# A change to a kernel

A Trainium2 kernel in raw Bass. Each change is traced through the code before it is run; then its result is given, and at the end why.

## The inputs

From the reference program:

~~~python
D_MODEL = 2048
BATCH = 1
SEQ = 256
DEPTH = 1
HEAD_DIM = 128
N_SB_HEADS = 8
N_DSA_HEADS = 8
N_IDX_HEADS = 16
IDX_DIM = 64
ROPE_THETA = 500000.0
ROPE_DIM = HEAD_DIM // 4
IDX_ROPE_DIM = IDX_DIM // 4
MAX_TOPK = 256
D_FF = 5632
CONV_WIDTH = 3
Q_BLOCK = 128
EPS = 1e-6
SB_W = N_SB_HEADS * HEAD_DIM
DSA_W = N_DSA_HEADS * HEAD_DIM
IDX_QW = N_IDX_HEADS * IDX_DIM
IN_SPLITS = (SB_W, SB_W, SB_W, DSA_W, DSA_W, DSA_W, IDX_QW, IDX_DIM, N_IDX_HEADS, D_MODEL, D_MODEL)
IN_COLS = sum(IN_SPLITS)
IN_OFFSETS = tuple(int(v) for v in np.cumsum(IN_SPLITS)[:-1])
kernel_name = "hybrid_stickbreak_dsa_convffn"
_drawn_inputs = setup_inputs
def setup_inputs(seed: int = 0) -> dict:
    key = jax.random.key(seed)
    ks = jax.random.split(key, 13)
    f32 = jnp.float32
    x = jax.random.normal(ks[0], (BATCH, SEQ, D_MODEL), f32)
    positions = jnp.broadcast_to(jnp.arange(SEQ, dtype=jnp.int32), (BATCH, SEQ))
    attn_norm_g = 1.0 + 0.02 * jax.random.normal(ks[1], (D_MODEL,), f32)
    w_in = jax.random.normal(ks[2], (D_MODEL, IN_COLS), f32) * D_MODEL ** -0.5
    q_norm_g = 1.0 + 0.02 * jax.random.normal(ks[3], (HEAD_DIM,), f32)
    k_norm_g = 1.0 + 0.02 * jax.random.normal(ks[4], (HEAD_DIM,), f32)
    w_branch = jax.random.normal(ks[5], (SB_W + DSA_W, D_MODEL), f32) * SB_W ** -0.5
    w_out = jax.random.normal(ks[6], (D_MODEL, D_MODEL), f32) * D_MODEL ** -0.5
    ffn_norm_g = 1.0 + 0.02 * jax.random.normal(ks[7], (D_MODEL,), f32)
    w_up = jax.random.normal(ks[8], (D_MODEL, 2 * D_FF), f32) * D_MODEL ** -0.5
    conv_w = jax.random.normal(ks[9], (CONV_WIDTH, 2 * D_FF), f32) * CONV_WIDTH ** -0.5
    conv_b = 0.01 * jax.random.normal(ks[10], (2 * D_FF,), f32)
    w_down = jax.random.normal(ks[11], (D_FF, D_MODEL), f32) * D_FF ** -0.5
    return {"x": x, "positions": positions, "attn_norm_g": attn_norm_g, "w_in": w_in,
            "q_norm_g": q_norm_g, "k_norm_g": k_norm_g, "w_branch": w_branch, "w_out": w_out,
            "ffn_norm_g": ffn_norm_g, "w_up": w_up, "conv_w": conv_w, "conv_b": conv_b,
            "w_down": w_down}
def setup_inputs(seed=0):
    import zlib
    import numpy as np
    out = dict(_drawn_inputs(seed))
    spreads = {}
    factors = {'attn_norm_g': 3.152, 'q_norm_g': 8.0, 'k_norm_g': 8.0, 'ffn_norm_g': 3.947, 'conv_b': 8.0}
    for name, (base, spread) in spreads.items():
        noise = np.random.default_rng([zlib.crc32(name.encode()), seed]).standard_normal(out[name].shape)
        drawn = base * np.exp(spread * noise) if base else spread * noise
        out[name] = __import__('jax').numpy.asarray(drawn.astype(out[name].dtype))
    for name, factor in factors.items():
        out[name] = (out[name] * factor).astype(out[name].dtype)
    return out
~~~

## The kernel

This version passes the check below. Parts that the changes do not touch are left out, as marked.

~~~python
import math
from collections import namedtuple
import numpy as np
import concourse.bass as bass
from concourse import mybir
from contextlib import ExitStack
def hybrid_layer(nc, x, positions, attn_norm_g, w_in, q_norm_g, k_norm_g, w_branch, w_out,
                 ffn_norm_g, w_up, conv_w, conv_b, w_down, out):
    f32 = mybir.dt.float32
    f32r = mybir.dt.float32r
    i32 = mybir.dt.int32
    ACT = mybir.ActivationFunctionType
# ... lines 13 to 16 left out
    S, D = x.shape[1], x.shape[2]
# ... lines 18 to 43 left out
    Step = namedtuple("Step", "m pair made chunk raw")
    S_BLOCKS = range(2, NB)
# ... lines 46 to 59 left out
    def block_steps(orders, chunk, raw):
        table = []
        for b, order in orders.items():
            for kind, pair in order:
                made = pair if kind == "summed" else None
                table.append(Step(b, pair, made, chunk, raw + 2 * len(table)))
                chunk += 2 if made is None else 4
# ... lines 67 to 78 left out
    PART = {s.chunk + k: (s, k) for s in ROW_STEPS + OUT_STEPS
            for k in range(2 if s.made is None else 4)}
    ROW_S = [s for s in ROW_STEPS + OUT_STEPS if s.made is not None]
# ... lines 82 to 101 left out
    ROW_JOINS = 8 * len(S_BLOCKS)
# ... lines 103 to 114 left out
    def down_steps():
# ... lines 116 to 124 left out
        table, chunk = [], C_DOWN
        for i, (m, pair, made) in enumerate(first + second):
            table.append(Step(m, pair, made, chunk, 2 * i))
            chunk += 2 if made is None else 4
# ... lines 129 to 139 left out
    S_LIST = [s for s in STEPS if s.made is not None]
# ... lines 141 to 158 left out
    with ctx:
# ... lines 160 to 292 left out
        def stage(step):
            return int(step.m in OUT_BLOCKS)
# ... lines 295 to 327 left out
        xT_lo = sem("xT_lo")
# ... lines 329 to 334 left out
        row_joined = sem("row_joined")
# ... lines 336 to 427 left out
        down_full = sem("down_full")
# ... lines 429 to 454 left out
        def _(sp):
# ... lines 456 to 477 left out
            def load_step(step, w, col):
                for k in range(2):
                    q = step.raw + k
                    slot, old = ROW_SLOT[q], ROW_BEFORE[q]
                    if old is not None:
                        was = (ROW_STEPS + OUT_STEPS)[old // 2]
                        wait_alone(sp, lo_done, was.chunk + old % 2 + 1)
                        if was.made is not None:
                            wait_alone(sp, (sum13_done, sum4_done)[old % 2],
                                       ROW_S.index(was) + 1)
                    elif slot < SLOTS:
                        wait_alone(sp, lo_done, (ROWS_AT[2], C_OUT)[stage(step)] - SLOTS + slot + 1)
                    elif stage(step):
                        wait_alone(sp, sig_done, 8 * 4)
                    kt = 2 * step.pair + k
                    load(slot, raw_s[stage(step)][slot][:, :],
# ... lines 494 to 507 left out
            for i, step in enumerate(STEPS):
                for k in range(2):
# ... lines 510 to 515 left out
                    else:
                        was = STEPS[old // 2]
                        wait_alone(sp, lo_done, was.chunk + old % 2 + 1)
                        if was.made is not None:
# ... lines 520 to 537 left out
        def _(act):
# ... lines 539 to 589 left out
            def chunk_hi(c):
# ... lines 591 to 594 left out
                if step.made is None or k < 2:
                    q = step.raw + k
                    src = raw_s[stage(step)][ROW_SLOT[q]]
                    act.wait_ge(w_landed[ROW_SLOT[q]], 16 * ROW_TURN[q])
                elif k == 2:
                    src = ssum13[stage(step)]
                    act.wait_ge(sum13_done, ROW_S.index(step) + 1)
                else:
                    src = ssum24[stage(step)]
                    act.wait_ge(sum2_done, ROW_S.index(step) + 1)
                    act.wait_ge(sum4_done, ROW_S.index(step) + 1)
                width = GRP if step.made is not None and k == 0 else 2 * GRP
# ... lines 607 to 678 left out
            def block_out(c):
                for b, end in BLOCK_END.items():
                    last = FAR_LAST[b]
                    if c == last + 4:
                        act.wait_ge(w_used, last + 1)
                        if b > 2:
                            act.wait_ge(row_joined, 8 * (b - 2))
# ... lines 686 to 730 left out
            act.wait_ge(row_joined, 8 * 2)
# ... lines 732 to 804 left out
            def square(n):
                m, h, t = n // 4, n // 2 % 2, n % 2
                act.wait_ge(row_joined, ROW_JOINS + 12 * (m + 1))
# ... lines 808 to 911 left out
            for i, step in enumerate(STEPS):
                if step.made is None:
# ... lines 914 to 922 left out
        def _(dve):
# ... lines 924 to 940 left out
                for t in range(TH):
                    dve.tensor_scalar(diag[:, t, :], ident[:, :], rstd2[:, t:t + 1], None,
                                      ALU.mult).then_inc(diag_done, 1)
            def transposed_lo(dst, gain, k, kts, bank=B):
                for kt in kts:
                    dve.wait_ge(xT_hi, k * KT + kt + 1)
                    dve.scalar_tensor_tensor(
                        dst[:, kt, S:2 * S], bank[kt % 4][:, 0:S],
                        params[:, gain + kt:gain + kt + 1], dst[:, kt, 0:S].bitcast(f32),
                        ALU.mult, ALU.subtract).then_inc(xT_lo, 1)
            prime(dve, score_add, taken_done, sb_done, ds_done)
            steps = [0]
            def then(instruction):
                steps[0] += 1
                instruction.then_inc(trig_step, 1)
                dve.wait_ge(trig_step, steps[0])
            def angles():
                dve.wait_ge(pos_in, 16 * TH)
                dve.wait_ge(freq_set, HALF)
                then(dve.tensor_copy(pos_f[:, :], pos_i[:, :]))
                for q in range(2):
                    for t in range(TH):
                        then(dve.tensor_scalar(ang[:, q, t, :], freq[:, :], pos_f[:, t:t + 1], None,
                                               ALU.mult))
                for q in range(2):
                    then(dve.tensor_scalar(turn[:, q, :, :], ang[:, q, :, :], 1.0 / (2 * math.pi),
                                           0.25 * q, ALU.mult, ALU.add))
                then(dve.tensor_scalar(turn[:, :, :, :], turn[:, :, :, :], ROUND, None, ALU.add))
                then(dve.tensor_scalar(turn[:, :, :, :], turn[:, :, :, :], -ROUND, None, ALU.add))
                def flat(t):
                    return t[:, :, :, :].rearrange("p a b c -> p (a b c)")
                for piece in (TWO_PI_A, TWO_PI_B, TWO_PI_C):
                    then(dve.scalar_tensor_tensor(flat(ang), flat(turn), -piece, flat(ang),
                                                  ALU.mult, ALU.add))
                then(dve.tensor_scalar(ang[:, 1, :, :], ang[:, 1, :, :], math.pi / 2, None,
                                       ALU.add))
                dve.tensor_scalar(flat(ang), flat(ang), SIN_MAX, -SIN_MAX, ALU.min, ALU.max)\
                    .then_inc(angle_done, 1)
            dve.wait_ge(params_done, 1)
            for c in range(C_ROWS):
                if c == C_ROWS - 1:
                    split(c, width=TAIL_CK * TAIL)
                transposed_lo(hT, 0, 0, range(TAIL_CK * c, TAIL_CK * (c + 1)))
                if c < C_ROWS - 1:
                    split(c, width=TAIL_CK * TAIL)
            for c in range(C_ROWS, C_ROWS + AHEAD):
                split(c)
            dve.wait_ge(tailT_half, 1)
            dve.tensor_tensor(tailT[0:TAIL, :], A[2][0:TAIL, 0:S], tailT[0:TAIL, :], ALU.add)\
                .then_inc(tailT_done, 1)
            def tables():
                dve.wait_ge(sin_done, 1)
                for r in range(4):
                    for e in range(2):
                        dve.tensor_copy(cos_d[:, r, e * HALF:(e + 1) * HALF], trig[:, 1, r % 2, :])\
                            .then_inc(cos_set, 1)
                        dve.tensor_scalar(sin_d[:, r, e * HALF:(e + 1) * HALF],
                                          trig[:, 0, r % 2, :], (-1.0, 1.0)[e], None, ALU.mult)\
                            .then_inc(cos_set, 1)
                for e in range(2):
                    cols = slice(e * IHALF, (e + 1) * IHALF)
                    dve.tensor_copy(cos_i[:, :, cols], trig[:, 1, :, 0:HALF:2])\
                        .then_inc(cos_set, 1)
                    dve.tensor_scalar(sin_i[:, :, cols], trig[:, 0, :, 0:HALF:2],
                                      (-1.0, 1.0)[e], None, ALU.mult).then_inc(cos_set, 1)
            halves = ((0, 0, P), (1, P, KEYS))
            def chunk_lo(c):
                if c not in PART:
                    split(c)
                    return
                (step, k), s = PART[c], c % SLOTS
                if step.made is None or k < 2:
                    src = raw_s[stage(step)][ROW_SLOT[step.raw + k]]
                else:
                    src = (ssum13, ssum24)[k - 2][stage(step)]
                width = GRP if step.made is not None and k == 0 else 2 * GRP
                dve.wait_ge(hi_done, c + 1)
                dve.tensor_tensor(lo[s][:, 0:width], src[:, 0:width],
                                  hi[s][:, 0:width].bitcast(f32), ALU.subtract)\
                    .then_inc(lo_done, 1)
# ... lines 1021 to 1027 stand in the diff
                        for q in (step.raw, step.raw + 1):
                            dve.wait_ge(w_landed[ROW_SLOT[q]], 16 * ROW_TURN[q])
                        if n:
                            dve.wait_ge(lo_done, ROW_S[n - 1].chunk + 3)
                        dve.wait_ge(left_done, 2 * stage(step) + 2)
                        dve.tensor_tensor(s13[:, 0:GRP], b1[:, 0:GRP], b1[:, GRP:2 * GRP], ALU.add)
                        dve.tensor_tensor(s13[:, GRP:2 * GRP], b1[:, GRP:2 * GRP],
                                          b2[:, GRP:2 * GRP], ALU.add).then_inc(sum13_done, 1)
                    if c == second_at:
                        dve.wait_ge(sum13_done, n + 1)
                        if n:
                            dve.wait_ge(lo_done, ROW_S[n - 1].chunk + 4)
                        dve.tensor_tensor(s24[:, 0:GRP], s13[:, 0:GRP], b2[:, GRP:2 * GRP],
                                          ALU.add).then_inc(sum2_done, 1)
                        dve.wait_ge(sum2_done, n + 1)
                        dve.tensor_tensor(s24[:, GRP:2 * GRP], s24[:, 0:GRP], b2[:, 0:GRP],
                                          ALU.add).then_inc(sum4_done, 1)
            def sums_whole(i):
                a = left_pairs(i).bitcast(f32)
                if i < 2:
                    dve.wait_ge(xT_lo, KT)
                else:
                    dve.wait_ge(mT_done, 4 * (i - 1))
                dve.tensor_tensor(whole_s[i // 2][:, 0:left_count(i), :, :], a[:, :, :, 0, :],
                                  a[:, :, :, 1, :], ALU.add).then_inc(whole_done, 1)
            def sums_diff(i):
                f, d = [x_[i // 2][:, 0:left_count(i)] for x_ in (whole_s, left_sraw)]
                if i:
                    dve.wait_ge(left_done, i)
                dve.wait_ge(whole_done, i + 1)
                dve.tensor_tensor(d[:, :, 0, :], f[:, :, 0, P:S], f[:, :, 1, P:S], ALU.subtract)\
                    .then_inc(left1_raw, 1)
                dve.tensor_tensor(d[:, :, 2, :], f[:, :, 0, 0:P], f[:, :, 0, P:S], ALU.subtract)
            def sums_rest(i):
                f, d = [x_[i // 2][:, 0:left_count(i)] for x_ in (whole_s, left_sraw)]
                dve.wait_ge(left1_raw, i + 1)
                dve.tensor_tensor(d[:, :, 1, :], d[:, :, 0, :], f[:, :, 0, 0:P], ALU.subtract)\
                    .then_inc(left2_raw, 1)
                dve.wait_ge(left2_raw, i + 1)
                dve.tensor_tensor(d[:, :, 3, :], d[:, :, 1, :], f[:, :, 1, 0:P], ALU.add)\
                    .then_inc(left4_raw, 1)
            def sums_lo(i):
                at_, n = 2 * (i % 2), left_count(i)
                left = left_s[i // 2]
                dve.wait_ge(left_hi, i + 1)
                dve.tensor_tensor(left[:, at_:at_ + n, :, 1, :], left_sraw[i // 2][:, 0:n, :, :],
                                  left[:, at_:at_ + n, :, 0, :].bitcast(f32), ALU.subtract)\
                    .then_inc(left_done, 1)
            def first_block(i):
                if i == 0:
                    dve.wait_ge(const_sel, 2)
                    mean_squares(0, 2)
                if i == 2:
                    rms_diagonal(0)
                if i == 3:
                    angles()
                if i == 4:
                    dve.wait_ge(tok_done, TH)
                    dve.tensor_scalar(wix[:, :, :], tail[:, :, ID:TAIL], IDX_SCALE, None,
                                      ALU.mult).then_inc(wix_done, 1)
                if i == 6:
                    tables()
                if i == 7:
                    sums_whole(0)
                if i == 8:
                    sums_diff(0)
                if i == 9:
                    sums_rest(0)
                if i == 11:
                    sums_lo(0)
                if i == 12:
                    dve.wait_ge(ikT_hi, 2)
                    for h in range(2):
                        rows = slice(h * ID, (h + 1) * ID)
                        dve.tensor_tensor(ikT_lo[rows, h, :], B[0][rows, 0:S],
                                          ikT[rows, h, :].bitcast(f32), ALU.subtract)\
                            .then_inc(ikT_done, 1)
                if i == 12:
                    sums_whole(1)
                if i == 13:
# ... lines 1108 to 1131 left out
            def join(b, i):
                n = b - 2
                one_, five, two, three = far_out[b]
                def into_tok(o, term):
# ... lines 1136 to 1138 left out
                    dve.scalar_tensor_tensor(cols, term[:, :], rstd2[:, t:t + 1], cols,
                                             ALU.mult, ALU.add).then_inc(row_joined, 1)
                if i == 0:
                    dve.wait_ge(far_copied, 4 * n + 4)
                    dve.tensor_tensor(two[:, :], two[:, :], one_[:, :], ALU.add)\
                        .then_inc(row_joined, 1)
                if i == 1:
                    dve.wait_ge(row_joined, 8 * n + 1)
                    dve.tensor_tensor(three[:, :], three[:, :], two[:, :], ALU.add)\
                        .then_inc(row_joined, 1)
                if i == 2:
                    dve.wait_ge(row_joined, 8 * n + 2)
                    dve.tensor_tensor(two[:, :], five[:, :], two[:, :], ALU.subtract)\
                        .then_inc(row_joined, 1)
                if i == 3:
                    dve.wait_ge(row_joined, 8 * n + 3)
                    dve.tensor_tensor(five[:, :], five[:, :], three[:, :], ALU.subtract)\
                        .then_inc(row_joined, 1)
# ... lines 1157 to 1160 left out
                if i == 6:
                    dve.wait_ge(row_joined, 8 * n + 4)
# ... lines 1163 to 1305 left out
            def out_add(m, o, term):
                t, h = o // 2, o % 2
                cols = y[:, t, (2 * m + h) * GRP:(2 * m + h + 1) * GRP]
                dve.tensor_tensor(cols, cols, term, ALU.add).then_inc(row_joined, 1)
            def out_sums(m, n):
                one_, five, two, three = far_out[NB + m]
                before = ROW_JOINS + 12 * m
                if n == 0:
                    dve.wait_ge(far_copied, 4 * (3 + m) + 4)
                    dve.tensor_tensor(two[:, :], two[:, :], one_[:, :], ALU.add)\
                        .then_inc(row_joined, 1)
                    dve.wait_ge(row_joined, before + 1)
                    dve.tensor_tensor(three[:, :], three[:, :], two[:, :], ALU.add)\
                        .then_inc(row_joined, 1)
                if n == 1:
                    dve.wait_ge(x_again, 16 * 4 * (m + 1))
                    dve.wait_ge(row_joined, before + 2)
                    out_add(m, 0, one_[:, :])
                    out_add(m, 2, three[:, :])
                if n == 2:
                    dve.tensor_tensor(two[:, :], five[:, :], two[:, :], ALU.subtract)\
                        .then_inc(row_joined, 1)
                    dve.tensor_tensor(five[:, :], five[:, :], three[:, :], ALU.subtract)\
                        .then_inc(row_joined, 1)
                if n == 3:
                    dve.wait_ge(row_joined, before + 6)
                    out_add(m, 1, two[:, :])
                    out_add(m, 3, five[:, :])
            def out_near(o):
                dve.wait_ge(near_copied, o + 1)
                dve.wait_ge(row_joined, ROW_JOINS + 8)
                out_add(0, o, near_out[o][:, :])
            for c in range(C_OUT + AHEAD, C_UP + AHEAD):
# ... lines 1339 to 1355 left out
                if c == C_UP + 2:
                    dve.wait_ge(row_joined, ROW_JOINS + 20)
# ... lines 1358 to 1541 left out
            for i, step in enumerate(STEPS):
                if step.made is None:
                    after = STEPS[i + 1] if i + 1 < len(STEPS) else None
                    down_plain(i, step, after if after is not None and after.made is not None
# ... lines 1546 to 1568 left out
        def _(pool):
# ... lines 1570 to 1714 left out
            for m, used in enumerate((C_OUT + 4, OUT_AT[1] + 2)):
                if m:
                    pool.wait_ge(row_joined, ROW_JOINS + 3)
# ... lines 1718 to 1760 left out
        def _(pe):
# ... lines 1762 to 1799 left out
            def transposes(k, kts, src, bank=B):
                for kt in kts:
                    if kt >= 4:
                        pe.wait_ge(xT_lo, k * KT + kt - 3)
                    for t in range(TH):
                        i = pe.transpose(bank[kt % 4][:, t * P:(t + 1) * P],
                                         src[:, t, kt * P:(kt + 1) * P], ident[:, :])
                    i.then_inc(xT_full, 1)
# ... lines 1808 to 1929 left out
            def src_part(step, kt, t):
                src = (hT, mT)[stage(step)]
                return src[:, kt, t * P:(t + 1) * P], src[:, kt, S + t * P:S + (t + 1) * P]
            def rows_plain(step, last):
                for k in range(2):
# ... lines 1935 to 1937 left out
                    if stage(step):
# ... lines 1939 to 1946 left out
                    if step is OUT_STEPS[-2] and k == 1:
                        pe.wait_ge(far_copied, S_COPIES)
                        pe.wait_ge(row_joined, ROW_JOINS + 12)
                        transposes(1, range(4), y, A)
            def rows_summed(step, end):
                b, c, k = step.m, step.chunk, step.pair
                near, far = NEAR[b], FAR[b]
                left = left_s[stage(step)]
                s1, s2, s3, s4 = [(left[:, step.made, j, 0, :], left[:, step.made, j, 1, :])
# ... lines 1956 to 1960 left out
                pe.wait_ge(left_done, 2 * stage(step) + step.made // 2 + 1)
# ... lines 1962 to 1968 left out
            for step in ROW_STEPS:
                if step.made is None:
# ... lines 1971 to 1998 left out
            with pe.Fori(0, NH) as h:
                def free_gate(ct):
                    pe.wait_ge(col_done, 16 + 4 * h - 4 + ct + 1)
                for j in range(CPG):
                    cols_chunk(C_GATES + CPG * h + j + 1, j % SLOTS, hT,
                               range(CK * j, CK * (j + 1)), A, j == 0, j == CPG - 1,
                               free_gate, col_full)
                    if j == 0:
                        pe.wait_ge(staged_qk, 3 * h + 3)
                        pe.wait_ge(qkT_done, 8)
                        mm(B[0][:, 0:S], sb_k[:, 0:P], sb_q[:, :], True, True)
                        mm(B[0][:, S:KEYS], sb_k[:, P:S], sb_q[:, P:S], False, True)\
                            .then_inc(z_full, 1)
                        mm(B[1][:, 0:P], ds_qk[:, 0:P], ds_qk[:, S:S + P], True, True)
                        mm(B[1][:, P:KEYS], ds_qk[:, P:S], ds_qk[:, S:2 * S], True, True)\
                            .then_inc(logit_full, 1)
                    if j == 4:
                        pe.wait_ge(neg_set, 2)
                        pe.wait_ge(stay_lo_done, h + 1)
                        for part_ in (stay_hi, stay_lo):
                            mm(B[0][:, 0:KEYS], neg_tri_r[:, :], part_[:, :], False, True)
                        for part_ in (stay_hi, stay_lo):
                            i = mm(B[0][:, P:S], neg_one_r[:, :], part_[:, S:KEYS], False, True)
                        i.then_inc(suffix_full, 1)
                        pe.wait_ge(prob_done, 2 * h + 2)
                        pe.wait_ge(ds_done, 1 + h)
                        for k in range(3):
                            i = pe.transpose(B[3][:, k * P:(k + 1) * P],
                                             prob[:, k * P:(k + 1) * P], ident[:, :])
                        i.then_inc(probT_full, 1)
                for bank, v, w, full, ready, done in (
                        (B[2], sb_v, stick, sb_full, stick_done, sb_done),
                        (B[3], ds_v, probT, ds_full, probT_done, None)):
                        pe.wait_ge(ready, h + 1)
                        if done is not None:
                            pe.wait_ge(done, 1 + h)
                        pe.wait_ge(staged_v, 2 * h + 2)
                        mm(bank[:, 0:S], v[:, 0, :], w[:, 0:S], True, True)
                        mm(bank[:, P:S], v[:, 1, :], w[:, S:KEYS], False, True).then_inc(full, 1)
            def branch_body(n):
                first_group = isinstance(n, int)
                def free_sb(ct):
                    pe.wait_ge(col_done, 48 + 4 * n - 4 + ct + 1)
                def free_ds(ct):
                    if not first_group:
                        pe.wait_ge(bcol_done, 4 * n - 4 + ct + 1)
                for j in range(CPG):
                    if first_group and j < 4:
                        pe.wait_ge(sb_done, 1 + CK * (j + 1))
                    if first_group and j == 4:
                        pe.wait_ge(ds_done, 1 + NH)
                    cols_chunk(C_BRANCH + CPG * n + j + 1, j % SLOTS, oT,
                               range(CK * j, CK * (j + 1)), (A, B)[j // 4], j % 4 == 0,
                               j % 4 == 3, (free_sb, free_ds)[j // 4],
                               (col_full, bcol_full)[j // 4])
            branch_body(0)
            with pe.Fori(1, 4) as n:
                branch_body(n)
            for step in OUT_STEPS:
                if step.made is None:
                    rows_plain(step, step.pair == KT // 2 - 1)
                else:
                    rows_summed(step, step.chunk == FAR_LAST[step.m])
            def up_body(n):
                first_pair = isinstance(n, int)
                def free_a(ct):
                    if first_pair:
                        pe.wait_ge(xT_lo, KT + ct + 1)
                    else:
                        pe.wait_ge(col_done, 64 + 4 * n - 4 + ct + 1)
                def free_b(ct):
                    if first_pair:
                        pe.wait_ge(rms_done, 2)
                    else:
                        pe.wait_ge(bcol_done, 16 + 4 * n - 4 + ct + 1)
                for b in range(2):
                    for j in range(CPG):
                        if first_pair and b == 0:
                            pe.wait_ge(xT_lo, KT + CK * (j + 1))
                        cols_chunk(C_UP + b * CPG + 2 * CPG * n + j + 1, j % SLOTS, h2T,
# ... lines 2079 to 2087 stand in the diff
            with pe.Fori(1, NU) as n:
                up_body(n)
            touched = set()
            def down_product(m, bank, c, half, xh, xl, last=False):
                o = banks.index(bank)
                first = (m, o) not in touched
                touched.add((m, o))
                if first and m == 0:
                    if o < 4:
                        pe.wait_ge(col_done, 64 + 4 * NU)
                    else:
                        pe.wait_ge(bcol_done, 16 + 4 * NU)
                elif first:
                    pe.wait_ge(y_summed, summed(0, ("11p2", "12v3", "21q4", "22e8", "11p1",
                                                    "22v5", "u2", "u3")[o]))
                    if o == 4:
                        pe.wait_ge(far_copied, S_COPIES + 1)
                cols = slice(half * GRP, (half + 1) * GRP)
                wh, wl = hi[c % SLOTS][:, cols], lo[c % SLOTS][:, cols]
                mm(bank[:, :], xh, wh, first, False)
                mm(bank[:, :], xl, wh, False, False)
                return mm(bank[:, :], xh, wl, False, last)
            def ff_part(kt, t):
                return ffT[:, kt, t * P:(t + 1) * P], ffT[:, kt, S + t * P:S + (t + 1) * P]
            def down_plain(step, last):
                for k in range(2):
                    c, kt = step.chunk + k, 2 * step.pair + k
                    end = last and k == 1
                    pe.wait_ge(lo_done, c + 1)
                    if step.m == 0:
                        pe.wait_ge(ffT_done, kt + 1)
                    for t in range(TH):
                        for h in range(2):
                            i = down_product(step.m, DIRECT[step.m][2 * t + h], c, h, *ff_part(kt, t), end)
                            if end and (t, h) != (1, 1):
                                i.then_inc(down_full, 1)
                    i.then_inc(w_used, 1)
            def down_summed(step):
                m, c, k, end = step.m, step.chunk, step.pair, step is S_LAST[step.m]
                near, far = DIRECT[m], PARTIAL[m]
                batch, at_ = divmod(step.made, 2)
                s2, s3, s4 = [(leftb[batch][:, at_, j, 0, :], leftb[batch][:, at_, j, 1, :])
                              for j in range(3)]
                pe.wait_ge(lo_done, c + 1)
                down_product(m, far[0], c, 0, *ff_part(2 * k, 0), end).then_inc(w_used, 1)
                pe.wait_ge(lo_done, c + 2)
                down_product(m, near[0], c + 1, 0, *ff_part(2 * k + 1, 0))
                pe.wait_ge(left_done, S_BATCHES + 2 * batch + 2)
                down_product(m, near[1], c + 1, 1, *s4).then_inc(w_used, 1)
                pe.wait_ge(lo_done, c + 3)
                down_product(m, far[1], c + 2, 0, *ff_part(2 * k, 1), end)
                down_product(m, far[3], c + 2, 1, *s3, end).then_inc(w_used, 1)
                pe.wait_ge(lo_done, c + 4)
                down_product(m, far[2], c + 3, 0, *s2, end)
                down_product(m, near[2], c + 3, 1, *ff_part(2 * k + 1, 1)).then_inc(w_used, 1)
            for i, step in enumerate(STEPS):
                if step.made is None:
                    down_plain(step, i in (PAIRS - 1, 2 * PAIRS - 1))
                else:
                    down_summed(step)
_INS = ["x", "positions", "attn_norm_g", "w_in", "q_norm_g", "k_norm_g", "w_branch", "w_out",
        "ffn_norm_g", "w_up", "conv_w", "conv_b", "w_down"]
def kernel(**inputs):
    import concourse.bacc as bacc
    from concourse.bass_utils import run_bass_kernel_spmd
    nc = bacc.Bacc("TRN2", target_bir_lowering=False, num_devices=1)
    arrays, args = {}, []
    for name in _INS:
        a = np.ascontiguousarray(inputs[name])
        arrays[f"in_{name}"] = a
        args.append(nc.dram_tensor(f"in_{name}", a.shape, mybir.dt.from_np(a.dtype),
                                   kind="ExternalInput").ap())
    shape = inputs["x"].shape
    out = nc.dram_tensor("out", shape, mybir.dt.float32, kind="ExternalOutput").ap()
    hybrid_layer(nc, *args, out)
    r = run_bass_kernel_spmd(nc, [arrays], core_ids=[0])
    return r.results[0]["out"]
~~~

## The check

Each version is built for the chip and then run in the instruction-level simulator with its race detector on. The run must end, and the outputs must be finite and agree with the reference within bounds. A version can fail by a data race, a semaphore race, a deadlock, NaN or inf, wrong values, a read of memory that it has not written, or a refusal by the build. The simulator fills memory that was never written with NaN and refuses most reads of bytes that still belong to an earlier tile.

## Change 1, to the kernel above

~~~diff
--- before.py
+++ after.py
@@ -1021,7 +1021,8 @@
             def weight_sums(c):
                 for n, step in enumerate(ROW_S):
                     first_at = step.chunk - (1 if stage(step) else 2)
-                    second_at = step.chunk - (0 if stage(step) else 1)
+                    second_at = step.chunk + (1 if stage(step) and step.made == 1
+                                              else 0 if stage(step) else -1)
                     b1, b2 = [raw_s[stage(step)][ROW_SLOT[step.raw + k]] for k in range(2)]
                     s13, s24 = ssum13[stage(step)], ssum24[stage(step)]
                     if c == first_at:
@@ -2079,9 +2080,9 @@
                                    range(CK * j, CK * (j + 1)), (A, B)[b], j == 0,
                                    j == CPG - 1, (free_a, free_b)[b],
                                    (col_full, bcol_full)[b])
-                        if first_pair and b == 0 and j < 6:
-                            pe.wait_ge(row_joined, ROW_JOINS + (22 if j == 0 else 24))
-                            transposes(1, [4 + 2 * j, 5 + 2 * j], y)
+                        if first_pair and b == 0 and j in (0, 2, 4):
+                            pe.wait_ge(row_joined, ROW_JOINS + 24)
+                            transposes(1, range(4 + 2 * j, 8 + 2 * j), y)
                         if first_pair and b == 0 and j == 6:
                             spread_rms(1)
             up_body(0)
~~~

### Trace

1. Hunk by hunk.
   - Hunk 1: in `weight_sums`, `second_at` for output-stage steps with `made == 1` moves from `step.chunk` to `step.chunk + 1`. Other output steps keep +0 and row steps keep -1. It touches `ssum24`, `sum2_done` and `sum4_done`.
   - Hunk 2: in `up_body(0)`, b == 0, six pairs of transposes at j = 0..5 become groups of four at j = 0, 2, 4. The first wait rises from ROW_JOINS + 22 to + 24. It touches `y`, banks `B[0..3]`, `xT_full`, `xT_lo` and `row_joined`.

2. Hunk 1, values. Let a `made == 1` step start at chunk C. First sum is at C-1, second now at C+1. Is `s24` ready for its readers? ACT reads it at k == 3, chunk C+3, behind `act.wait_ge(sum2_done, ROW_S.index(step) + 1)` and the same wait on `sum4_done`. VectorE reads it in `chunk_lo(C+3)`, behind `hi_done` C+4, which follows those ACT waits. Both consumers remain later than C+1, so there is no stale read.

3. Do counts stay in ROW_S order? A summed step uses four chunks, so the next one starts at C+4 or later; its first sum is at C+3 or later and its second at C+4 or later. Thus the n-th increment still belongs to step n. Writing `s24` still waits for `lo_done` at the previous step's chunk + 4, which is at most C. That is already behind in VectorE's queue.

4. Can a raw slot be overwritten while the later sum reads `b2`? Slot reuse in `load_step` waits `(sum13_done, sum4_done)[old % 2]`; the second row waits `sum4_done`, signalled by the instruction after the `b2[:, GRP:2 * GRP]` read, itself behind `wait_ge(sum2_done, n + 1)`. The overwrite is held. `s13` is overwritten only by step n+1 at C+3 or later, after this same queue has passed its `sum2_done` wait.

5. Can the move form a cycle? Before the sum at C+1, VectorE needs `hi_done` up to chunk C+1. ACT's hi for C and C+1 reads raw rows, and of the sums C+2 needs only `sum13_done`, issued at C-1. None needs the moved sum. A join waiting on `far_copied` could matter if it stood before the sum at C+1 while its ACT copy stood after hi of C+3. `OUT_AT` and the loop placing those joins are left out, so that remains an unseen residue.

6. Hunk 2, coverage. j = 0 gives kt 4..7, j = 2 gives 8..11, j = 4 gives 12..15: the same twelve, same order, one `xT_full` each. Originally j = 0..5 gave 4,5 / 6,7 / 8,9 / 10,11 / 12,13 / 14,15. None is issued later than before, so `xT_full` consumers gain no delay by order.

7. Is the bank free? kt 4..7 write `B[0..3]`. The wait for 24 comes before all four; the old code asked 24 only before `B[2]`, `B[3]`. Each output block adds 12: two, two, two, two in `out_sums`, plus four near additions, so 24 is the last value and covers every write of `y`. Later writes wait `pe.wait_ge(xT_lo, k * KT + kt - 3)`: kt 8 needs 17+4 = 21, the lo of kt 4, which itself follows `xT_hi`. Both readers are finished before the overwrite.

8. Does a stronger wait deadlock? With KT = 16 and CK = 2, at j = 0 kt 7 waits `xT_lo` 20. Formerly 20 was required before j = 1's chunk, and `free_a` names up to 16 + 4 = 20 for bank A at j = 0. At j = 2, kt 11 waits 24, formerly needed by j = 3; at j = 4, kt 15 waits 28, formerly needed by j = 5. No w_used increment lies between the old and new positions.

9. The 24 wait itself moves from after j = 1's chunk to after j = 0's. Does VectorE need j = 1 for the last two additions? They belong to the loop ending before `C_UP + AHEAD`, with `if c == C_UP + 2:` waiting 20. Their exact lines are left out; nothing printed makes them depend on the second up chunk.

10. Accumulation in A is untouched by transposes in B. At j = 6 `spread_rms(1)` still follows every transpose and the `xT_lo` 30 wait.

11. Weighing: no race or wrong value follows. The riskiest new access is kt 6, 7 into `B[2]`, `B[3]` at j = 0, closed by `pe.wait_ge(row_joined, ROW_JOINS + 24)`. The remaining doubt is a hang through unseen placement of joins. The forecast is a pass.

Verdict before the run: it passes the check (chance of passing: 77 in 100).

### Result

The version passed the check.

## Why change 1 passed

A near version failed with a data race:

~~~text
PsumBankConflict: PSUM bank conflict (core 0): PE WRITE(bank6) and the earlier DVE READ(bank6) both use PSUM bank 6, partitions 0-31, and nothing orders them: the earlier instruction is DVE instruction #774 and engine PE is only synchronized with DVE instructions through #773.
Prior Instruction I-4730 : DVE TensorTensor wait:S[down_full]>=15 out=[dt.float32@y_54_set+3072:[[4096, 128], [1, 512]]] in=[dt.float32@y_54_set+3072:[[4096, 128], [1, 512]], dt.float32@bank6_set:[[512, 128], [1, 512]]] op=AluOpType.add  update:S[row_joined]++1
[cut]
~~~

From that version to this one:

~~~diff
--- before.py
+++ after.py
@@ -2082,5 +2082,5 @@
                                    (col_full, bcol_full)[b])
                         if first_pair and b == 0 and j in (0, 2, 4):
-                            pe.wait_ge(row_joined, ROW_JOINS + (22 if j == 0 else 24))
+                            pe.wait_ge(row_joined, ROW_JOINS + 24)
                             transposes(1, range(4 + 2 * j, 8 + 2 * j), y)
                         if first_pair and b == 0 and j == 6:
~~~

The easiest place to break is the first widened transpose group. At j = 0 it now writes kt 4..7 into `bank[kt % 4]`, so `B[2]` and `B[3]` are written one chunk earlier than before. The line that keeps this right is `pe.wait_ge(row_joined, ROW_JOINS + 24)`. Each output block gives 12 `row_joined` increments, eight in `out_sums` and four near additions, so 24 covers both blocks' additions.

The near version differs only in waiting for 22 at j = 0. The message shows DVE #774, an add with `update:S[row_joined]++1`, reading bank 6 while PE is synchronized only through #773. Its output offset 3072 = 2048 + 2·512 fits t = 1, h = 0 of block m = 1. The two remaining additions were therefore uncovered, and kt 6 or 7 wrote a bank whose earlier read nothing ordered before that write; bank 6 is likely `B[2]`.

The unchanged kernel also waited 22 at j = 0, but wrote only kt 4 and 5, into `B[0]` and `B[1]`, and asked 24 before kt 6 and 7. The PSUM page gives the deciding rule: two engines on one bank and quadrant must be ordered. The sum moved in `weight_sums` still precedes its readers: ACT waits `sum2_done` and `sum4_done`, and VectorE's `chunk_lo` waits the `hi_done` that follows.

On a chip. No chip run of this version is shown, and a pass in the simulator leaves that open.

The trace in hindsight. The forecast was right. Step 7 decided it: it saw that 24 now precedes all four transposes where the old code asked it only before `B[2]` and `B[3]`, and recounted 12 increments per block. It argued through writes of `y`; the message shows the same additions also read the banks.

Step 8 holds for the `xT_lo` waits it compares: 20, 24 and 28 were already asked just before the next `cols_chunk` call, so no call lies between; only the 24 wait on `row_joined`, which step 9 treats, moves across one. Steps 5 and 9 rested on left-out join placement; the pass settles those hang doubts for the simulator.

To carry over. When transposes are grouped earlier over rotating PSUM banks, recheck that the semaphore count waited for covers the last reader of every bank in the enlarged group, not only of the banks the old first group wrote.
